# A change to a kernel

A Trainium2 kernel in raw Bass. Each change is traced through the code before it is run; then its result is given, and at the end why.

## The inputs

From the reference program:

~~~python
D_MODEL = 1024
BATCH = 1
SEQ = 512
DEPTH = 1
MLA_HEADS = 8
MLA_Q_LORA = 256
MLA_KV_LORA = 128
MLA_NOPE = 64
MLA_ROPE = 32
MLA_V = 64
MLA_QK = MLA_NOPE + MLA_ROPE
MLA_WIDTH = MLA_HEADS * MLA_V
ROPE_THETA = 10000.0
FOX_HEADS = 8
FOX_HEAD_DIM = 64
FOX_WIDTH = FOX_HEADS * FOX_HEAD_DIM
Q_BLOCK = 128
IN_SPLIT_SIZES = (MLA_Q_LORA, MLA_KV_LORA, MLA_ROPE, FOX_WIDTH, FOX_WIDTH, FOX_WIDTH, FOX_HEADS, D_MODEL, D_MODEL)
IN_COLS = MLA_Q_LORA + MLA_KV_LORA + MLA_ROPE + 3 * FOX_WIDTH + FOX_HEADS + 2 * D_MODEL
N_EXPERTS = 64
N_GROUPS = 8
TOPK_GROUPS = 4
TOP_K = 6
D_EXPERT = 256
D_SHARED = 256
ROUTED_SCALE = 2.5
EXPERT_BLOCK = 128
N_MOD = 6
NORM_EPS = 1e-6
NEG_INF = -1e30
HEAD_DIM = 64
H_NSA = 4
H_DIL = 6
H_SB = 6
DIL_PAIRS = ((128, 1), (512, 4), (2048, 16))
N_DIL_GROUPS = len(DIL_PAIRS)
H_PER_DIL = H_DIL // N_DIL_GROUPS
CMP_LEN = 32
CMP_STRIDE = 16
CMP_HIDDEN = 128
SEL_BLOCK = 64
SEL_TOPK = 16
WIN_NSA = 512
D_FF = 4 * D_MODEL
RMS_EPS = 1e-6
def setup_inputs(seed=0):
    out = dict(first_inputs(seed))
    for name, value in second_inputs(seed + 1).items():
        if name != "x":
            out[name + "_2"] = value
    return out
def setup_inputs(seed=0):
    import zlib
    import numpy as np
    out = dict(_drawn_inputs(seed))
    spreads = {}
    factors = {'g_mix_norm': 3.141,
     'g_q_lat': 8.0,
     'g_kv_lat': 6.682,
     'norm_mix_2': 4.624,
     'norm_mlp_2': 3.387,
     'qk_gain_nsa_2': 8.0,
     'qk_gain_dil_2': 8.0,
     'cmp_pe_2': 2.871}
    for name, (base, spread) in spreads.items():
        noise = np.random.default_rng([zlib.crc32(name.encode()), seed]).standard_normal(out[name].shape)
        drawn = base * np.exp(spread * noise) if base else spread * noise
        out[name] = jnp.asarray(drawn.astype(out[name].dtype))
    for name, factor in factors.items():
        out[name] = (out[name] * factor).astype(out[name].dtype)
    return out
~~~

## The kernel

This version passes the check below. Parts that the changes do not touch are left out, as marked.

~~~python
from contextlib import ExitStack, contextmanager
import concourse.bass as bass
from concourse import mybir
F32 = mybir.dt.float32
BF16 = mybir.dt.bfloat16
I32 = mybir.dt.int32
U32 = mybir.dt.uint32
ACT = mybir.ActivationFunctionType
ALU = mybir.AluOpType
AX = mybir.AxisListType
P = 128
S = 512
NT = S // P
D = 1024
KD = D // P
# ... lines 16 to 22 left out
E = 64
NG = 8
TOPG = 4
TOPK = 6
F = 256
BLOCKS = S * TOPK // P + E
# ... lines 29 to 34 left out
FF = 4 * D
class Chain:
    def __init__(self, eng, sem):
        self.eng, self.sem, self.base, self.n = eng, sem, 0, 0
# ... lines 39 to 42 left out
class Ctx:
    def __init__(self, nc, ctx):
        self.nc, self.ctx, self.stage_sems = nc, ctx, []
    def sem(self, name):
        self.stage_sems.append(self.nc.alloc_semaphore(name))
        return self.stage_sems[-1]
# ... lines 49 to 55 left out
    def sb(self, name, shape, dt=F32, ctx=None):
        return (ctx or self.ctx).enter_context(self.nc.sbuf_tensor(name, shape, dt))
    def dram(self, name, shape, dt=F32):
        return self.nc.dram_tensor(name, shape, dt).ap()
def bcast_rows(row, n):
    return row.broadcast_to([P, n])
def setup_stage(g, io):
    nc = g.nc
    with g.stage() as st:
# ... lines 65 to 76 left out
        NS = 6 * D // 512
# ... lines 78 to 80 left out
        def _(sp):
# ... lines 82 to 88 left out
            sp.dma_start(g.mod[:], bcast_rows(io["b_mod"], 6 * D)).then_inc(s_const, 16)
# ... lines 90 to 92 left out
            with sp.Fori(0, NS // 3 - 1) as i:
                for j in range(3):
                    sp.wait_ge(s_ps, 3 * i + j + 1)
                    sp.dma_start(w[:, j], wmod[:, :, bass.ds((3 * i + j + 3) * 512, 512)]).then_inc(s_w[j], 16)
# ... lines 97 to 101 left out
        def _(dve):
# ... lines 103 to 106 left out
            link(nc.vector.memset(g.ones[:], 1.0))
# ... lines 108 to 110 left out
            with dve.Fori(0, NS // 3) as i:
                for j in range(3):
                    dve.wait_ge(s_ps, 3 * i + j + 1)
                    m = g.mod[:, bass.ds((3 * i + j) * 512, 512)]
# ... lines 115 to 130 left out
def norm_stage(g, name, gain, hT, scale=None, shift=None, h_dram=None, out_x=None):
    nc = g.nc
    with g.stage() as st:
        h = g.x if out_x else g.sb(name + "_h", [P, NT, D], ctx=st)
        junk = g.sb(name + "_junk", [P, NT, D], ctx=st) if out_x else h
        gain_sb = g.sb(name + "_gain", [P, D], ctx=st)
# ... lines 137 to 141 left out
        s_t = g.sem(name + "_turned")
# ... lines 143 to 146 left out
        def _(sp):
            sp.dma_start(gain_sb[:], bcast_rows(gain, D)).then_inc(s_gain, 16)
            if h_dram is not None:
# ... lines 150 to 154 left out
        def _(act):
# ... lines 156 to 160 left out
            if not out_x:
                for t in range(NT):
                    act.wait_ge(s_t, 2 * t + 1)
                    nc.scalar.copy(hT[:, 0:4, t * P:t * P + P], g.ps[:, 2 * t, :].rearrange("p (k q) -> p k q", k=4))
        @block.vector
        def _(dve):
            link = Chain(dve, s_dve)
            dve.wait_ge(s_gain, 16)
            if scale is not None:
                link(nc.vector.scalar_tensor_tensor(gain_sb[:], scale, 1.0, gain_sb[:], ALU.add, ALU.mult))
            dve.wait_ge(s_sq, NT)
            nc.vector.tensor_scalar(stat[:, 1, :], stat[:, 0, :], 1.0 / D, EPS, ALU.mult, ALU.add).then_inc(s_ms, 1)
            dve.wait_ge(s_sq, NT + 1)
            link(nc.vector.reciprocal(stat[:, 1, :], stat[:, 2, :]))
            for t in range(NT):
                ins = nc.vector.scalar_tensor_tensor(h[:, t, :], g.x[:, t, :], stat[:, 1, t:t + 1], gain_sb[:],
                                                     ALU.mult, ALU.mult)
                if shift is not None:
# ... lines 179 to 181 left out
            if not out_x:
                for t in range(NT):
                    dve.wait_ge(s_t, 2 * t + 2)
                    nc.vector.tensor_copy(hT[:, 4:8, t * P:t * P + P],
                                          g.ps[:, 2 * t + 1, :].rearrange("p (k q) -> p k q", k=4))
        if not out_x:
            @block.tensor
            def _(pe):
                for t in range(NT):
                    pe.wait_ge(s_h, t + 1)
                    for half in range(2):
# ... lines 193 to 195 left out
                        tr.then_inc(s_t, 1)
def turn_stage(g, name, rows, width, cols, dram=None):
    nc = g.nc
    n = width // P
    with g.stage() as st:
        s_t = g.sem(name + "_turned")
        s_act = g.sem(name + "_act_evacuated")
        s_dve = g.sem(name + "_dve_evacuated")
        s_st = g.sem(name + "_stored")
        block = st.enter_context(nc.Block())
        if dram is not None:
            @block.sync
            def _(sp):
                for k in range(n):
                    sp.wait_ge((s_act, s_dve)[k % 2], k // 2 + 1)
                    sp.dma_start(dram[k * P:k * P + P, :], cols[:, k, :]).then_inc(s_st, 16)
                sp.wait_ge(s_st, 16 * n)
        @block.tensor
        def _(pe):
            for k in range(n):
# ... lines 216 to 219 left out
                tr.then_inc(s_t, 1)
        @block.scalar
        def _(act):
            for k in range(0, n, 2):
                act.wait_ge(s_t, k + 1)
                nc.scalar.copy(cols[:, k, :], g.ps[:, k % 8, :]).then_inc(s_act, 1)
        @block.vector
        def _(dve):
            for k in range(1, n, 2):
                dve.wait_ge(s_t, k + 1)
                nc.vector.tensor_copy(cols[:, k, :], g.ps[:, k % 8, :]).then_inc(s_dve, 1)
def project1_stage(g, io, hT, t1):
# ... lines 232 to 235 left out
    with g.stage() as st:
# ... lines 237 to 245 left out
        s_st = g.sem("fox_qk_stored")
# ... lines 247 to 268 left out
        def _(sp):
# ... lines 270 to 273 left out
            for side in range(2):
# ... lines 275 to 277 left out
                sp.dma_start(dst, qk[:, side]).then_inc(s_st, 16)
            sp.wait_ge(s_st, 32)
# ... lines 280 to 327 left out
def latent_stage(g, io, t1):
    nc = g.nc
    lat, rope = t1["lat"], t1["rope"]
    with g.stage() as st:
# ... lines 332 to 343 left out
        s_t = g.sem("latent_turned")
# ... lines 345 to 350 left out
        s_st = g.sem("kpe_and_forget_stored")
# ... lines 352 to 359 left out
        def _(sp):
# ... lines 361 to 364 left out
            sp.dma_start(t1["kpe_dram"], kpe[:, 0, :]).then_inc(s_st, 16)
            sp.wait_ge(s_k, 2)
            sp.dma_start(t1["fqa_dram"][:, 0, :], fg[:, 4, :]).then_inc(s_st, 16)
            sp.dma_start(t1["fqa_dram"][:, 1, :], fg[:, 3, :]).then_inc(s_st, 16)
            sp.dma_start(t1["fka_dram"][:, 0, :], fg[:, 3, :]).then_inc(s_st, 16)
            sp.dma_start(t1["fka_dram"][:, 1, :], fg[:, 5, :]).then_inc(s_st, 16)
            sp.wait_ge(s_st, 80)
        @block.scalar
        def _(act):
# ... lines 374 to 380 left out
            nc.scalar.activation(fg[:, 1, :], fg[:, 0, :], ACT.Exp).then_inc(s_acts, 1)
# ... lines 382 to 387 left out
        def _(dve):
# ... lines 389 to 409 left out
            link(nc.vector.scalar_tensor_tensor(fg[:, 0, :], t1["fl"][:], 0.0, fg[:, 2, :], ALU.min, ALU.subtract))
# ... lines 411 to 425 left out
            for k in range(3):
                dve.wait_ge(s_t, k + 1)
                nc.vector.tensor_copy(t1["latT"][:, k, :], g.ps[:, k, :])
        @block.tensor
        def _(pe):
            pe.wait_ge(s_n, NT)
            for k in range(3):
                for t in range(NT):
                    tr = nc.tensor.transpose(g.ps[:, k, t * P:t * P + P], lat[:, t, k * P:k * P + P], g.ident[:])
                tr.then_inc(s_t, 1)
def up_stage(g, io, t1):
    nc = g.nc
    MLA_SCALE = 96 ** -0.5
    with g.stage() as st:
# ... lines 440 to 453 left out
        s_st = g.sem("up_stored")
# ... lines 455 to 459 left out
        def _(sp):
# ... lines 461 to 468 left out
            sp.dma_start(t1["qn_dram"].rearrange("(t p) s -> p t s", p=P), qn[:]).then_inc(s_st, 16)
            sp.wait_ge(s_act, 8)
            sp.dma_start(t1["kn_dram"].rearrange("(t p) s -> p t s", p=P), kn[:]).then_inc(s_st, 16)
            sp.wait_ge(s_rot, 2)
            sp.dma_start(t1["qp_dram"].rearrange("(t p) s -> p t s", p=P), qp[:, :, 0, :]).then_inc(s_st, 16)
            sp.wait_ge(s_st, 48)
# ... lines 475 to 518 left out
def at_least(eng, sem, base, value):
    if not isinstance(base, int) or base + value > 0:
        eng.wait_ge(sem, base + value)
# ... lines 522 to 528 left out
def lagging(base, u, lag, drain):
    if (isinstance(base, int) and base == 0 and u < lag) or (drain and u >= lag):
        return None
    return (u - lag) % 8, u < lag
def fetch_heads(g, eng, heads, q, kk, q_parts, k_parts, s_qk, s_s):
    def fetch(head, j):
        for dst, parts in ((q, q_parts), (kk, k_parts)):
            r = 0
            for src, n, row in parts:
                eng.dma_start(dst[r:r + n, j, :], src[bass.ds(row(head), n), :]).then_inc(s_qk[j], 16)
# ... lines 539 to 545 left out
def attention_stage(g, name, heads, q_parts, k_parts, v, out, mask, stats=None):
# ... lines 547 to 549 left out
    with g.stage() as st:
# ... lines 551 to 554 left out
        stats = g.sb(name + "_stats", [P, 2, 4 * heads], ctx=st) if stats is None else stats
# ... lines 556 to 559 left out
        s_p = g.sem(name + "_probs_ready")
        s_t = g.sem(name + "_turned")
# ... lines 562 to 571 left out
        def _(pe):
            def body(i, base, drain):
                for u in range(8):
                    j, t = u // 4, u % 4
                    n = (t + 1) * P
                    if not drain:
                        if t == 0:
                            pe.wait_ge(s_qk[j], loads * i + loads)
                        at_least(pe, s_m, base, u - 3)
                        at_least(pe, s_p, base, u - 3)
# ... lines 582 to 586 left out
                    if (at := lagging(base, u, LT, drain)) is not None:
                        a = at[0]
                        at_least(pe, s_p, base, u - LT + 1)
                        at_least(pe, s_pt, base, u - LT - 1)
# ... lines 591 to 593 left out
                        tr.then_inc(s_t, 1)
                    if (at := lagging(base, u, LV, drain)) is not None:
                        a, head = at[0], 2 * i + at[0] // 4 - 2 * at[1]
                        at_least(pe, s_pt, base, u - LV + 1)
                        at_least(pe, s_od, base, u - LV - 1)
# ... lines 599 to 604 left out
        def _(act):
            def body(i, base, drain):
                for u in range(8):
                    n = (u % 4 + 1) * P
                    if not drain:
                        at_least(act, s_t, base, u - 3)
                        at_least(act, s_m, base, u + 1)
                        col = bass.ds(8 * i + u, 1)
                        nc.scalar.activation(p[:, u % 4, 0:n], g.ps[:, u % 4, 0:n], ACT.Exp, bias=stats[:, 0, col],
                                             accum_out=stats[:, 1, col]).then_inc(s_p, 1)
                    if (at := lagging(base, u, LT, drain)) is not None:
                        a = at[0]
                        at_least(act, s_t, base, u - LT + 1)
                        at_least(act, s_o, base, u - LT - 3)
# ... lines 619 to 623 left out
        def _(dve):
            def body(i, base, drain):
                for u in range(8):
                    if not drain:
                        at_least(dve, s_s, base, u + 1)
                        nc.vector.tensor_reduce(stats[:, 0, bass.ds(8 * i + u, 1)], g.ps[:, u % 4, 0:(u % 4 + 1) * P],
                                                AX.X, ALU.max, negate=True).then_inc(s_m, 1)
                    if (at := lagging(base, u, LV, drain)) is not None:
                        a, head = at[0], 2 * i + at[0] // 4 - 2 * at[1]
                        at_least(dve, s_p, base, u - LV + 1)
                        nc.vector.reciprocal(rl[:, a:a + 1], stats[:, 1, bass.ds(8 * i + u - LV, 1)]).then_inc(s_rl, 1)
                        at_least(dve, s_rl, base, u - LV + 1)
                        at_least(dve, s_o, base, u - LV + 1)
# ... lines 637 to 639 left out
def merge_stage(g, io, oT, gates, merged):
    nc = g.nc
    with g.stage() as st:
        w = g.sb("wo", [P, 2, 4, D], ctx=st)
# ... lines 644 to 666 left out
        def _(dve):
            link = Chain(dve, s_dve)
            for c in range(8):
                t, n = c // 2, c % 2
                dve.wait_ge(s_ps, c + 1)
                for j in range(2):
                    col = j * D + n * 512
# ... lines 674 to 680 left out
def add_product_stage(g, name, colsT, w_dram, kt, gate=None):
    nc = g.nc
    with g.stage() as st:
        w = g.sb(name + "_w", [P, kt, D], ctx=st)
# ... lines 685 to 702 left out
        def _(dve):
            link = Chain(dve, s_dve)
            for c in range(8):
# ... lines 706 to 708 left out
                if gate is None:
# ... lines 710 to 722 left out
def block1_mixer(g, io, dbg):
    nc = g.nc
    with ExitStack() as a:
        fq, fk = g.dram("fq_T", [HW, S]), g.dram("fk_T", [HW, S])
        fqa, fka = g.dram("fq_extra", [H1, 2, S]), g.dram("fk_extra", [H1, 2, S])
        qn, kn, qp, kpe = (g.dram(n, [r, S]) for n, r in (("qn_T", HW), ("kn_T", HW), ("qp_T", H1 * ROPE), ("kpe_T", ROPE)))
        t1 = {"fq_dram": fq, "fk_dram": fk, "fqa_dram": fqa, "fka_dram": fka, "qn_dram": qn, "kn_dram": kn,
              "qp_dram": qp, "kpe_dram": kpe}
        gates = t1["gates"] = g.sb("gates", [P, NT, 2 * D], ctx=a)
        with ExitStack() as b:
            t1["v_fox"] = g.sb("v_fox", [P, NT, HW], ctx=b)
            t1["v_mla"] = g.sb("v_mla", [P, NT, HW], ctx=b)
            with ExitStack() as c:
# ... lines 736 to 738 left out
                with ExitStack() as d:
                    hT = g.sb("h1T", [P, KD, S], ctx=d)
                    norm_stage(g, "mix1", io["g_mix_norm"], hT, scale=g.mod[:, D:2 * D], shift=g.mod[:, 0:D])
# ... lines 742 to 749 left out
            attention_stage(g, "mla", H1, [(qn, NOPE, lambda h: h * NOPE), (qp, ROPE, lambda h: h * ROPE)],
                            [(kn, NOPE, lambda h: h * NOPE), (kpe, ROPE, lambda h: h * 0)],
                            lambda b, h: t1["v_mla"][:, b, bass.ds(h * DH, DH)],
                            lambda t, h: o[:, t, bass.ds(h * DH, DH)], causal)
            fqa2, fka2 = fqa.rearrange("h r s -> (h r) s"), fka.rearrange("h r s -> (h r) s")
            attention_stage(g, "fox", H1, [(fq, DH, lambda h: h * DH), (fqa2, 2, lambda h: h * 2)],
                            [(fk, DH, lambda h: h * DH), (fka2, 2, lambda h: h * 2)],
                            lambda b, h: t1["v_fox"][:, b, bass.ds(h * DH, DH)],
                            lambda t, h: o[:, t, bass.ds(h * DH + HW, DH)], causal)
# ... lines 759 to 764 left out
            turn_stage(g, "mergeturn", merged, D, oT)
            add_product_stage(g, "out1", oT, io["w_out"][0], KD, gate=g.mod[:, 2 * D:3 * D])
def shared_stage(g, io, hT, acc):
    nc = g.nc
    with g.stage() as st:
        wg = g.sb("shg", [P, KD, F], ctx=st)
        wu = g.sb("shu", [P, KD, F], ctx=st)
        wd = g.sb("shd", [P, 2, D], ctx=st)
# ... lines 773 to 820 left out
def route_stage(g, io, hT, r):
    nc = g.nc
    with g.stage() as st:
# ... lines 824 to 834 left out
        oh = g.sb("onehot", [P, NT, TOPK, E], ctx=st)
        tmp = g.sb("route_tmp", [P, TOPK, E], ctx=st)
# ... lines 837 to 841 left out
        asg = g.sb("assignment_ids", [P, NT, TOPK], I32, ctx=st)
        lists = g.sb("row_lists", [P, BLOCKS + 4], I32, ctx=st)
        rb = g.sb("row_blocks", [BLOCKS + 4, P], I32, ctx=st)
        rbf = g.sb("row_blocks_f", [BLOCKS + 4, P], ctx=st)
# ... lines 846 to 858 left out
        NB = BLOCKS + 4
        @block.sync
        def _(sp):
# ... lines 862 to 870 left out
            sp.wait_ge(s_scat, 16 * NT * TOPK)
# ... lines 872 to 874 left out
        def _(pool):
# ... lines 876 to 878 left out
            for t in range(NT):
                for k in range(TOPK):
                    pool.indirect_dma_start(
                        r["row_asg"], bass.IndirectOffsetOnAxis(ap=r["dest"][:, t, k:k + 1], axis=0),
                        asg[:, t, k:k + 1], None).then_inc(s_scat, 16)
        @block.tensor
        def _(pe):
# ... lines 886 to 892 left out
            for t in range(NT):
                for b in range(t + 1):
                    mm = nc.tensor.matmul(g.ps[:, 4 + t, 0:E], g.tri[:] if b == t else g.ones[:], A[:, b, :],
                                          start=b == 0, stop=b == t)
                mm.then_inc(s_ps, 1)
            for b in range(NT):
                mm = nc.tensor.matmul(g.ps[:, 0, 0:E], g.ones[:], A[:, b, :], start=b == 0, stop=b == NT - 1)
# ... lines 900 to 908 left out
        def _(dve):
# ... lines 910 to 941 left out
            for t in range(NT):
                for k in range(TOPK):
# ... lines 944 to 947 left out
            v.memset(cnt[:, 4, :], 1.0).then_inc(s_A, 1)
            for t in range(NT):
                link(v.tensor_tensor(tmp[:], oh[:, t], sc[:, t, :].unsqueeze(1).broadcast_to([P, TOPK, E]), ALU.mult))
                link(v.tensor_reduce(r["gate"][:, t, :], tmp[:], AX.X, ALU.add))
                link(v.tensor_reduce(gsum[:, 0, t:t + 1], r["gate"][:, t, :], AX.X, ALU.add))
                link(v.reciprocal(gsum[:, 1, t:t + 1], gsum[:, 0, t:t + 1]))
                link(v.tensor_scalar(r["gate"][:, t, :], r["gate"][:, t, :], gsum[:, 1, t:t + 1], ROUTED_SCALE,
                                     ALU.mult, ALU.mult))
            dve.wait_ge(s_ps, 2 * NT + 1)
            link(v.tensor_copy(cnt[:, 0, :], g.ps[:, 0, 0:E]))
            link(v.tensor_scalar(cnt[:, 1, :], cnt[:, 0, :], 0.0, None, ALU.is_gt))
            for j in range(1, NT):
                link(v.scalar_tensor_tensor(cnt[:, 1, :], cnt[:, 0, :], float(P * j), cnt[:, 1, :], ALU.is_gt, ALU.add))
            link(v.tensor_tensor_scan(cnt[:, 2, :], cnt[:, 4, :], cnt[:, 1, :], 0.0, ALU.mult, ALU.add))
            link(v.tensor_tensor(cnt[:, 3, :], cnt[:, 2, :], cnt[:, 1, :], ALU.subtract))
            link(v.tensor_scalar(cnt[:, 3, :], cnt[:, 3, :], float(P), None, ALU.mult))
            for t in range(NT):
                link(v.tensor_tensor(row[:, t, :], g.ps[:, 4 + t, 0:E], cnt[:, 3, :], ALU.add))
                link(v.tensor_tensor(tmp[:], oh[:, t], row[:, t, :].unsqueeze(1).broadcast_to([P, TOPK, E]), ALU.mult))
                link(v.tensor_reduce(gf[:, t, 0:TOPK], tmp[:], AX.X, ALU.add))
                link(v.tensor_copy(r["dest"][:, t, :], gf[:, t, 0:TOPK]))
            v.tensor_copy(r["n_col"][:], cnt[:, 2, E - 1:E]).then_inc(s_dest, 1)
            link(v.tensor_scalar(be[:, 0:E], cnt[:, 2, :], g.iota[:, P:P + 1], None, ALU.is_le))
            link(v.tensor_reduce(be[:, E:E + 1], be[:, 0:E], AX.X, ALU.add))
            link(v.tensor_scalar(be[:, E:E + 1], be[:, E:E + 1], float(E - 1), None, ALU.min))
            v.tensor_copy(r["be_col"][:], be[:, E:E + 1]).then_inc(s_be, 1)
            dve.wait_ge(s_rb, 16)
            v.tensor_copy(rbf[:], rb[:]).then_inc(s_rbf, 1)
# ... lines 976 to 982 stand in the diff
    STEPS = BLOCKS + 4
    with g.stage() as st:
        wgu = g.sb("wgu", [P, R, KD, 2 * F], ctx=st)
        wd = g.sb("wd", [P, R, 2, D], ctx=st)
        idx = g.sb("row_index", [P, 2], I32, ctx=st)
        oidx = g.sb("out_index", [P, 2], U32, ctx=st)
        xg = g.sb("xg", [P, 2, D], ctx=st)
        xT = g.sb("xgT", [P, 2, KD, P], ctx=st)
        sg = g.sb("exp_sig", [P, F], ctx=st)
        h = g.sb("exp_h", [P, F], ctx=st)
        hT = g.sb("exp_hT", [P, 2, 2, P], ctx=st)
        y = g.sb("exp_y", [P, 2, D], ctx=st)
        s_w = [g.sem(f"expert_weights_loaded{i}") for i in range(R)]
# ... lines 996 to 1001 stand in the diff
        s_xd = g.sem("rows_turned_dve_copied")
        s_gu = g.sem("gate_up_ready")
        s_sg = g.sem("expert_sigmoid_ready")
        s_g = g.sem("expert_gate_ready")
        s_h = g.sem("expert_hidden_ready")
        s_ht = g.sem("hidden_turned")
        s_hc = g.sem("hidden_turned_copied")
        s_dn = g.sem("down_ready")
        s_ya = g.sem("y_act_copied")
        s_yd = g.sem("y_dve_copied")
        s_st = [g.sem(f"y_stored{i}") for i in range(2)]
        wg_d = io["w_exp_gate"][0].rearrange("e (k p) f -> e p k f", p=P)
        wu_d = io["w_exp_up"][0].rearrange("e (k p) f -> e p k f", p=P)
        wd_d = io["w_exp_down"][0].rearrange("e (k p) n -> e p k n", p=P)
        block = st.enter_context(nc.Block())
        def steps(eng, body, first_only=None):
            for u in range(R):
                body(u, u, True)
            with eng.Fori(1, STEPS // R) as i:
                for u in range(R):
                    body(R * i + u, u, False, i)
        def used_blocks(eng):
            return eng.value_load(r["n_col"][0:1, 0:1], min_val=24, max_val=BLOCKS)
        @block.sync
        def _(sp):
            used = used_blocks(sp)
            def fetch(b, u):
                e = sp.value_load(r["be_row"][0:1, bass.ds(b, 1)], min_val=0, max_val=E - 1)
                sp.dma_start(wgu[:, u, :, 0:F], wg_d[bass.ds(e, 1)].rearrange("a p k f -> p (a k) f")).then_inc(s_w[u], 16)
                sp.dma_start(wgu[:, u, :, F:2 * F], wu_d[bass.ds(e, 1)].rearrange("a p k f -> p (a k) f")).then_inc(s_w[u], 16)
                sp.dma_start(wd[:, u], wd_d[bass.ds(e, 1)].rearrange("a p k n -> p (a k) n")).then_inc(s_w[u], 16)
            def body(b, u, first, i=0):
                if first:
                    fetch(b, u)
                    return
                with sp.If(b < used):
                    sp.wait_ge(s_dn, b - 3)
                    fetch(b, u)
            steps(sp, body)
        @block.gpsimd
        def _(pool):
            used = used_blocks(pool)
            def gather(b, u, first, i=0):
                if not (first and u < 2):
                    pool.wait_ge(s_xt, b - 1)
                nc.gpsimd.tensor_copy(idx[:, u % 2:u % 2 + 1], r["row_tok"][:, bass.ds(b, 1)]).then_inc(s_i, 1)
# ... lines 1048 to 1054 stand in the diff
                nc.gpsimd.tensor_copy(oidx[:, u % 2:u % 2 + 1], r["row_asg_cols"][:, bass.ds(b - 4, 1)]).then_inc(s_oi, 1)
# ... lines 1056 to 1062 stand in the diff
                    return
                with pool.If(b < used + 4):
# ... lines 1065 to 1070 stand in the diff
        @block.tensor
        def _(pe):
            used = used_blocks(pe)
            def turn_rows(b, u, i, first):
                pe.wait_ge(s_x[u % 2], 32 * i + 16 * (u // 2) + 16)
                if not (first and u == 0):
                    pe.wait_ge(s_xa, b)
                    pe.wait_ge(s_xd, b)
                for k in range(KD):
                    tr = nc.tensor.transpose(g.ps[:, k // 4, (k % 4) * P:(k % 4) * P + P],
                                             xg[:, u % 2, k * P:k * P + P], g.ident[:])
                tr.then_inc(s_xt, 1)
            def down(b, u, first):
                o = (u - 1) % R
                pe.wait_ge(s_hc, b)
                if not (first and u == 1):
                    pe.wait_ge(s_ya, b - 1)
                    pe.wait_ge(s_yd, b - 1)
                for n in range(2):
                    for k in range(2):
                        mm = nc.tensor.matmul(g.ps[:, 5 + n, :], hT[:, o % 2, k, :], wd[:, o, k, n * 512:n * 512 + 512],
                                              start=k == 0, stop=k == 1)
                mm.then_inc(s_dn, 1)
            def step(b, u, first, i):
                pe.wait_ge(s_w[u], 48 * i + 48)
                pe.wait_ge(s_xa, b + 1)
                pe.wait_ge(s_xd, b + 1)
                if not (first and u < 2):
                    pe.wait_ge(s_h, b - 1)
# ... lines 1100 to 1122 left out
        def _(act):
# ... lines 1124 to 1127 left out
            def copy_y(b, u, first, i):
                o = (u - 1) % 2
                act.wait_ge(s_dn, b)
                if not (first and u < 3):
                    act.wait_ge(s_st[o], 32 * i + 16 * ((u - 3) // 2) + 16)
# ... lines 1133 to 1155 left out
        def _(dve):
# ... lines 1157 to 1160 left out
            def copy_y(b, u, first, i):
                o = (u - 1) % 2
                dve.wait_ge(s_dn, b)
                if not (first and u < 3):
                    dve.wait_ge(s_st[o], 32 * i + 16 * ((u - 3) // 2) + 16)
# ... lines 1166 to 1188 left out
def combine_stage(g, r, acc, gate_f):
    nc = g.nc
    with g.stage() as st:
        yk = g.sb("yk", [P, 3, NT, D], ctx=st)
        s_y = [g.sem(f"y_loaded{i}") for i in range(3)]
        s_used = g.sem("y_added")
        s_dve = g.sem("combine_dve_steps")
        block = st.enter_context(nc.Block())
        @block.sync
        def _(sp):
            for k in range(TOPK):
                if k >= 3:
                    sp.wait_ge(s_used, 4 * (k - 2))
                sp.dma_start(yk[:, k % 3], r["y"][k * S:k * S + S, :].rearrange("(t p) d -> p t d", p=P)).then_inc(s_y[k % 3], 16)
        @block.vector
        def _(dve):
            link = Chain(dve, s_dve)
            for k in range(TOPK):
                dve.wait_ge(s_y[k % 3], 16 * (k // 3) + 16)
                for t in range(NT):
                    if k:
                        dve.wait_ge(s_used, 4 * (k - 1) + t + 1)
                    nc.vector.scalar_tensor_tensor(acc[:, t, :], yk[:, k % 3, t, :], r["gate"][:, t, k:k + 1],
                                                   acc[:, t, :], ALU.mult, ALU.add).then_inc(s_used, 1)
            for t in range(NT):
                dve.wait_ge(s_used, 4 * (TOPK - 1) + t + 1)
                link(nc.vector.tensor_tensor(acc[:, t, :], acc[:, t, :], gate_f, ALU.mult))
                nc.vector.tensor_tensor(g.x[:, t, :], g.x[:, t, :], acc[:, t, :], ALU.add)
def moe(g, io, dbg):
# ... lines 1218 to 1224 stand in the diff
             "row_asg_cols": g.sb("row_asg_cols", [P, BLOCKS + 4], U32, ctx=a),
             "row_tok": g.sb("row_tok", [P, BLOCKS + 4], I32, ctx=a)}
        acc = g.sb("moe_acc", [P, NT, D], ctx=a)
        with ExitStack() as b:
            hT = g.sb("h2T", [P, KD, S], ctx=b)
            norm_stage(g, "ffn1", io["g_ffn_norm"], hT, scale=g.mod[:, 4 * D:5 * D], shift=g.mod[:, 3 * D:4 * D],
                       h_dram=r["h"])
            shared_stage(g, io, hT, acc)
            route_stage(g, io, hT, r)
        expert_stage(g, io, r)
        combine_stage(g, r, acc, g.mod[:, 5 * D:6 * D])
def project2_stage(g, io, hT, p2):
    nc = g.nc
    w_in = io["w_in_2"][0].rearrange("(k p) n -> p k n", p=P)
    slabs = [(c, min(512, W2 - c)) for c in range(0, W2, 512)]
    with g.stage() as st:
        w = g.sb("win2", [P, 3, KD, 512], ctx=st)
        s_w = [g.sem(f"win2_loaded{i}") for i in range(3)]
        s_ps = g.sem("proj2_ready")
        s_act = g.sem("proj2_act_evacuated")
        s_dve = g.sem("proj2_dve_evacuated")
        block = st.enter_context(nc.Block())
        @block.sync
        def _(sp):
            for s, (c, width) in enumerate(slabs):
                if s >= 3:
                    sp.wait_ge(s_ps, 4 * (s - 2))
                sp.dma_start(w[:, s % 3, :, 0:width], w_in[:, :, c:c + width]).then_inc(s_w[s % 3], 16)
# ... lines 1253 to 1328 left out
def compressed_stage(g, io, kvT, qT, o_c):
# ... lines 1330 to 1332 left out
    with g.stage() as st:
# ... lines 1334 to 1362 left out
        s_x = g.sem("cmp_exponentials_ready")
        s_p = g.sem("cmp_probs_ready")
        s_t = g.sem("cmp_turned")
# ... lines 1366 to 1382 left out
        def _(pe):
# ... lines 1384 to 1399 left out
            pe.wait_ge(s_p, 1)
            for b in range(4):
                for i in range(4 * b, 4 * b + 4):
                    tr = nc.tensor.transpose(g.ps[0:N, b, (i % 4) * P:(i % 4) * P + P], p[:, i, :], g.ident[:])
                tr.then_inc(s_t, 1)
# ... lines 1405 to 1412 left out
        def _(act):
# ... lines 1414 to 1418 left out
            nc.scalar.activation(p[:], p[:], ACT.Exp).then_inc(s_x, 1)
            for b in range(4):
                act.wait_ge(s_t, b + 1)
                nc.scalar.copy(pT[:, 4 * b:4 * b + 4, :], g.ps[0:N, b, :].rearrange("p (i q) -> p i q", q=P)).then_inc(s_tc, 1)
        @block.vector
        def _(dve):
# ... lines 1425 to 1443 left out
            link(v.tensor_tensor(kc[:, 2, :], kc[:, 1, :], kc[:, 1, :], ALU.mult))
            link(v.tensor_reduce(ms[:, 0:1], kc[:, 2, :], AX.X, ALU.add))
            v.tensor_scalar(ms[:, 1:2], ms[:, 0:1], 1.0 / DH, EPS, ALU.mult, ALU.add).then_inc(s_ms, 1)
            dve.wait_ge(s_rt, 1)
            link(v.reciprocal(ms[:, 3:4], ms[:, 2:3]))
            v.scalar_tensor_tensor(kc[:, 0, :], kc[:, 1, :], ms[:, 3:4], gain[:], ALU.mult, ALU.mult).then_inc(s_kn, 1)
            dve.wait_ge(s_kt, 1)
            v.tensor_copy(kcT[0:DH, 0:N], g.ps[0:DH, 4, 0:N]).then_inc(s_kc, 1)
            dve.wait_ge(s_s, 1)
            for h in range(H_NSA):
                ins = v.tensor_tensor(p[:, 4 * h:4 * h + 4, :], g.ps[:, 5, 4 * h * N:4 * (h + 1) * N].rearrange("p (i n) -> p i n", n=N),
                                      mk[:, 1, :, 0:N], ALU.add)
            link(ins)
            link(v.tensor_reduce(m[:, 0, :], p[:], AX.X, ALU.max))
            v.tensor_tensor(p[:], p[:], m[:, 0, :].unsqueeze(2).broadcast_to([P, 16, N]), ALU.subtract).then_inc(s_e, 1)
            dve.wait_ge(s_x, 1)
            for h in range(H_NSA):
                ins = v.tensor_tensor(p[:, 4 * h:4 * h + 4, :], p[:, 4 * h:4 * h + 4, :], mk[:, 0, :, 0:N], ALU.mult)
            link(ins)
            link(v.tensor_reduce(m[:, 1, :], p[:], AX.X, ALU.add))
            link(v.tensor_scalar(m[:, 1, :], m[:, 1, :], 1e-30, None, ALU.max))
            link(v.reciprocal(m[:, 2, :], m[:, 1, :]))
            v.tensor_tensor(p[:], p[:], m[:, 2, :].unsqueeze(2).broadcast_to([P, 16, N]), ALU.mult).then_inc(s_p, 1)
            for b in range(2):
                dve.wait_ge(s_o, b + 1)
                v.tensor_copy(o_c[:, 8 * b:8 * b + 8, :], g.ps[:, 6 + b, :].rearrange("p (i d) -> p i d", d=DH))
def stick_stage(g, heads, q_parts, k_parts, v, out, mask):
    nc = g.nc
    LT, LV = 3, 5
# ... lines 1473 to 1481 stand in the diff
        s_qk = [g.sem(f"sb_qk_loaded{i}") for i in range(2)]
        s_s = g.sem("sb_scores_ready")
        s_ab = g.sem("sb_abs_ready")
        s_ex = g.sem("sb_exp_ready")
        s_ln = g.sem("sb_log_ready")
        s_sp = g.sem("sb_softplus_ready")
        s_su = g.sem("sb_sums_ready")
        s_x = g.sem("sb_exponents_ready")
        s_p = g.sem("sb_weights_ready")
        s_t = g.sem("sb_turned")
        s_pt = g.sem("sb_turned_copied")
        s_o = g.sem("sb_values_ready")
        s_od = g.sem("sb_out_done")
        s_one = g.sem("sb_ones_ready")
        loads = 16 * (len(q_parts) + len(k_parts))
        block = st.enter_context(nc.Block())
        @block.sync
        def _(sp):
            fetch_heads(g, sp, heads, q, kk, q_parts, k_parts, s_qk, s_s)
        @block.tensor
        def _(pe):
            def body(i, base, drain):
                for u in range(8):
                    j, t = u // 4, u % 4
                    n = (t + 1) * P
                    if not drain:
                        if t == 0:
                            pe.wait_ge(s_qk[j], loads * i + loads)
                        at_least(pe, s_ab, base, u - 3)
                        at_least(pe, s_x, base, u - 3)
                        mk, first = mask(i, t)
                        nc.tensor.matmul(g.ps[:, u % 4, 0:n], q[:, j, t * P:t * P + P], kk[:, j, 0:n],
                                         start=True, stop=False)
                        nc.tensor.matmul(g.ps[:, u % 4, first:n], g.identb[:], mk,
                                         start=False, stop=True).then_inc(s_s, 1)
                    if (at := lagging(base, u, LT, drain)) is not None:
                        a = at[0]
                        at_least(pe, s_p, base, u - LT + 1)
                        at_least(pe, s_pt, base, u - LT - 1)
                        for b in range(a % 4 + 1):
                            tr = nc.tensor.transpose(g.ps[:, 4 + a % 2, b * P:b * P + P], p[:, a % 4, b * P:b * P + P],
                                                     g.ident[:])
                        tr.then_inc(s_t, 1)
                    if (at := lagging(base, u, LV, drain)) is not None:
                        a, head = at[0], 2 * i + at[0] // 4 - 2 * at[1]
                        at_least(pe, s_pt, base, u - LV + 1)
                        at_least(pe, s_od, base, u - LV - 1)
                        for b in range(a % 4 + 1):
                            mm = nc.tensor.matmul(g.ps[:, 6 + a % 2, 0:DH], pt[:, a % 4, b, :], v(b, head),
                                                  start=b == 0, stop=b == a % 4)
                        mm.then_inc(s_o, 1)
            turns(pe, heads, body)
# ... lines 1534 to 1555 stand in the diff
            nc.vector.memset(ones[:], 1.0).then_inc(s_one, 1)
            dve.wait_ge(s_one, 1)
# ... lines 1558 to 1574 stand in the diff
                        at_least(dve, s_o, base, u - LT - 3)
# ... lines 1576 to 1581 stand in the diff
                        nc.vector.tensor_copy(out(a % 4, head), g.ps[:, 6 + a % 2, 0:DH]).then_inc(s_od, 1)
            turns(dve, heads, body)
def gather_heads_stage(g, o_c, o_nsa, o_dil, stats, gates, cat):
    nc = g.nc
    with g.stage() as st:
        lse = g.sb("lse", [P, 24], ctx=st)
        tmp = g.sb("gated", [P, 2, H_NSA, DH], ctx=st)
        al = g.sb("alpha", [P, 3, 8], ctx=st)
        mx = g.sb("lse_max", [P, 3, 8], ctx=st)
        s_ln = g.sem("log_sums_ready")
        s_e = g.sem("lse_exponents_ready")
        s_x = g.sem("lse_exponentials_ready")
        s_dve = g.sem("gather_dve_steps")
        block = st.enter_context(nc.Block())
        @block.scalar
        def _(act):
            nc.scalar.activation(lse[:], stats[:, 1, :], ACT.Ln).then_inc(s_ln, 1)
            act.wait_ge(s_e, 1)
            nc.scalar.activation(al[:], al[:], ACT.Exp).then_inc(s_x, 1)
        @block.vector
        def _(dve):
            link = Chain(dve, s_dve)
            v = nc.vector
            dve.wait_ge(s_ln, 1)
            link(v.tensor_tensor(lse[:], lse[:], stats[:, 0, :], ALU.subtract))
            link(v.tensor_tensor(mx[:, 0, :], lse[:, 0:8], lse[:, 8:16], ALU.max))
            link(v.tensor_tensor(mx[:, 0, :], mx[:, 0, :], lse[:, 16:24], ALU.max))
            v.tensor_tensor(al[:], lse[:].rearrange("p (g a) -> p g a", a=8), mx[:, 0:1, :].broadcast_to([P, 3, 8]),
                            ALU.subtract).then_inc(s_e, 1)
            for t in range(NT):
                gt = gates[:, t, :].rearrange("p (h b) -> p h b", b=3)
                c3 = cat[:, t, 0:256].rearrange("p (h d) -> p h d", d=DH)
                branches = [o_c[:].rearrange("p (h t) d -> p t h d", t=NT)[:, t]]
# ... lines 1615 to 1622 left out
            dve.wait_ge(s_x, 1)
# ... lines 1624 to 1637 left out
def mlp_up_stage(g, io, hT, u):
# ... lines 1639 to 1641 left out
    with g.stage() as st:
# ... lines 1643 to 1649 left out
        def _(sp):
            for j in range(2):
                sp.dma_start(w[:, j], w_up[:, :, j * 512:j * 512 + 512]).then_inc(s_w[j], 16)
            with sp.Fori(1, NS // 2) as i:
                for j in range(2):
                    sp.wait_ge(s_ps, 8 * i - 4 + 4 * j)
                    sp.dma_start(w[:, j], w_up[:, :, bass.ds((2 * i + j) * 512, 512)]).then_inc(s_w[j], 16)
        @block.tensor
        def _(pe):
            def body(i, base):
                for j in range(2):
                    pe.wait_ge(s_w[j], 16 * i + 16)
                    for m in range(4):
                        c = 4 * j + m
                        at_least(pe, s_sq, base, c - 7)
# ... lines 1665 to 1672 left out
        def _(act):
            with act.Fori(0, NS // 2) as i:
                for c in range(8):
                    act.wait_ge(s_ps, 8 * i + c + 1)
                    dst = u[:, bass.ds(8 * i + c, 1), :].rearrange("p a s -> p (a s)")
                    nc.scalar.activation(dst, g.ps[:, c, :], ACT.Relu).then_inc(s_re, 1)
        @block.vector
        def _(dve):
            with dve.Fori(0, NS // 2) as i:
                for c in range(8):
                    dve.wait_ge(s_re, 8 * i + c + 1)
                    dst = u[:, bass.ds(8 * i + c, 1), :].rearrange("p a s -> p (a s)")
                    nc.vector.tensor_tensor(dst, dst, dst, ALU.mult).then_inc(s_sq, 1)
def mlp_down_stage(g, io, u, out):
# ... lines 1687 to 1689 left out
    with g.stage() as st:
# ... lines 1691 to 1693 left out
        s_x = g.sem("x_ready")
# ... lines 1695 to 1698 left out
        def _(sp):
# ... lines 1700 to 1704 left out
            for n in range(2):
                sp.wait_ge(s_x, NT * n + NT)
# ... lines 1707 to 1719 left out
        def _(dve):
            for n in range(2):
                for t in range(NT):
                    dve.wait_ge(s_ps, NT * (4 * n + 3) + t + 1)
                    xs = g.x[:, t, n * 512:n * 512 + 512]
                    nc.vector.tensor_tensor(xs, g.ps[:, 4 * n + t, :], xs, ALU.add).then_inc(s_x, 1)
def block2(g, io, dbg, out):
    colsT = g.dram("heads_T", [N_COLS * DH, S])
    with ExitStack() as a:
# ... lines 1729 to 1735 left out
        with ExitStack() as b:
            cols = g.sb("cols2", [P, N_COLS // 2, S], ctx=b)
            with ExitStack() as c:
                qk = g.sb("qk2", [P, NT, N_COLS * DH], ctx=c)
                heads2_stage(g, io, p2, qk, gates)
                turn_stage(g, "heads2", qk, N_COLS * DH, cols, dram=colsT)
# ... lines 1742 to 1749 left out
        for j, (nm, kh) in enumerate((("sel", K_SEL), ("win", K_WIN))):
            attention_stage(g, nm, H_NSA, [(colsT, DH, lambda h: (h + Q_NSA) * DH), (aq, 2, lambda h: (h + H_DIL) * 2)],
                            [(colsT, DH, lambda h, kh=kh: h * 0 + kh * DH), (ak, 2, lambda h: h * 0)],
                            lambda b, h, j=j: p2[:, b, C2_KV + (3 + 2 * j) * DH:C2_KV + (4 + 2 * j) * DH],
                            lambda t, h, j=j: o_nsa[:, t, bass.ds(h * DH + 256 * j, DH)], causal)
        attention_stage(g, "dil", H_DIL, [(colsT, DH, lambda h: (h + Q_DIL) * DH), (aq, 2, lambda h: h * 2)],
                        [(colsT, DH, lambda h: (h + K_DIL) * DH), (ak, 2, lambda h: h * 0)],
                        lambda b, h: p2[:, b, bass.ds(h * DH + C2_B + 768, DH)],
                        lambda t, h: o_dil[:, t, bass.ds(h * DH, DH)],
                        lambda i, t: (g.mask[:, bass.ds(i + 2, 1), 384 - t * P:512].rearrange("p a s -> p (a s)"), 0),
                        stats=stats)
        stick_stage(g, H_SB, [(colsT, DH, lambda h: (h + Q_SB) * DH)], [(colsT, DH, lambda h: (h + K_SB) * DH)],
                    lambda b, h: p2[:, b, bass.ds(h * DH + C2_C + 768, DH)],
                    lambda t, h: cat[:, t, bass.ds(h * DH + 384, DH)],
# ... lines 1764 to 1780 left out
def build(nc, io, out, dbg={}, upto=9):
    with ExitStack() as ctx:
        g = Ctx(nc, ctx)
        g.ps = ctx.enter_context(nc.psum_tensor("ps", [P, 8, 512], F32))
        g.x = g.sb("x", [P, NT, D])
# ... lines 1786 to 1788 left out
        g.ones = g.sb("ones", [P, P])
# ... lines 1790 to 1792 left out
        with ExitStack() as b1:
            g.mod = g.sb("mod", [P, 6 * D], ctx=b1)
# ... lines 1795 to 1812 left out
def constants():
# ... lines 1814 to 1818 left out
    mask = np.stack([np.where(m, 0, NEG) for m in keep], axis=1).astype(f)
    freq = np.power(f(10000.0), -(np.arange(16, dtype=f) / f(16)))
    rope = np.stack([freq[np.arange(P) % 16], np.where(np.arange(P) % 32 < 16, -1, 1)], axis=1).astype(f)
    iota = np.concatenate([np.broadcast_to(np.arange(P), (P, P)), np.arange(P)[:, None] + P * np.arange(8)[None]], axis=1).astype(f)
    slopes = np.exp2(f(-8.0) * np.arange(1, 11, dtype=f) / f(10)).astype(f)
    t = np.arange(S, dtype=f)
    alibi_q = np.stack([-slopes[:, None] * t, np.broadcast_to(slopes[:, None], (10, S))], axis=1).astype(f)
    alibi_k = np.stack([np.ones(S), t]).astype(f)
    ends = 16 * np.arange(32) + 31
    alibi_c = np.stack([np.ones(32), ends]).astype(f)
    tok = np.arange(S).reshape(NT, P).T[:, :, None]
    seen = ((tok >= ends) & (np.arange(32) < N_CMP))
    cmp_mask = np.stack([seen.astype(f), np.where(seen, 0, NEG).astype(f)], axis=1)
    return {"const_ident": np.eye(P, dtype=f), "const_tri": np.triu(np.ones((P, P), f), 1), "const_mask": mask,
            "const_rope": rope, "const_iota": iota, "const_alibi_q": alibi_q.reshape(20, S), "const_alibi_k": alibi_k,
            "const_alibi_c": alibi_c, "const_cmp_mask": cmp_mask.astype(f),
            "const_assignments": (np.arange(TOPK * S, dtype=np.int32).reshape(TOPK, NT, P).transpose(2, 1, 0)).copy(),
            "const_pad_rows": TOPK * S + np.arange((BLOCKS + 4) * P, dtype=np.int32)[:, None]}
def kernel(**inputs):
# ... lines 1838 to 1846 left out
    out = nc.dram_tensor("out_0", (S, D), F32, kind="ExternalOutput").ap()
    build(nc, io, out)
    r = _run(nc, [arrays], core_ids=[0])
    return r.results[0]["out_0"].reshape(1, S, D)
~~~

## The check

Each version is built for the chip and then run in the instruction-level simulator with its race detector on. The run must end, and the outputs must be finite and agree with the reference within bounds. A version can fail by a data race, a semaphore race, a deadlock, NaN or inf, wrong values, a read of memory that it has not written, or a refusal by the build. The simulator fills memory that was never written with NaN and refuses most reads of bytes that still belong to an earlier tile.

## Change 1, to the kernel above

~~~diff
--- before.py
+++ after.py
@@ -976,7 +976,9 @@
             dve.wait_ge(s_ps, 2 * NT + 2)
             link(v.tensor_copy(lists[:], g.ps[:, 1, 0:NB]))
             v.tensor_copy(r["row_asg_cols"][:], lists[:])
-            v.tensor_scalar(r["row_tok"][:], lists[:], S - 1, None, ALU.bitwise_and)
+            link(v.tensor_scalar(r["row_tok"][:], lists[:], S - 1, None, ALU.bitwise_and))
+            link(v.tensor_scalar(lists[:], lists[:], float(TOPK * S), 4096.0, ALU.is_ge, ALU.mult))
+            v.tensor_tensor(r["row_tok"][:], r["row_tok"][:], lists[:], ALU.add)
 def expert_stage(g, io, r):
     nc = g.nc
     R = 4
@@ -996,6 +998,7 @@
         s_i = g.sem("row_index_ready")
         s_oi = g.sem("out_index_ready")
         s_seen = g.sem("index_seen")
+        s_zero = g.sem("row_buffers_zeroed")
         s_x = [g.sem(f"rows_gathered{i}") for i in range(2)]
         s_xt = g.sem("rows_turned")
         s_xa = g.sem("rows_turned_act_copied")
@@ -1048,7 +1051,8 @@
                 pool.wait_ge(s_i, b + 1)
                 pool.sem_inc(s_seen, 1)
                 pool.indirect_dma_start(xg[:, u % 2, :], None, r["h"],
-                                        bass.IndirectOffsetOnAxis(ap=idx[:, u % 2:u % 2 + 1], axis=0)).then_inc(s_x[u % 2], 16)
+                                        bass.IndirectOffsetOnAxis(ap=idx[:, u % 2:u % 2 + 1], axis=0),
+                                        bounds_check=S - 1, oob_is_err=False).then_inc(s_x[u % 2], 16)
             def scatter(b, u):
                 pool.wait_ge(s_ya, b - 3)
                 pool.wait_ge(s_yd, b - 3)
@@ -1056,7 +1060,8 @@
                 pool.wait_ge(s_oi, b - 3)
                 pool.sem_inc(s_seen, 1)
                 pool.indirect_dma_start(r["y"], bass.IndirectOffsetOnAxis(ap=oidx[:, u % 2:u % 2 + 1], axis=0),
-                                        y[:, u % 2, :], None).then_inc(s_st[u % 2], 16)
+                                        y[:, u % 2, :], None, bounds_check=TOPK * S - 1,
+                                        oob_is_err=False).then_inc(s_st[u % 2], 16)
             def body(b, u, first, i=0):
                 if first:
                     gather(b, u, first, i)
@@ -1065,6 +1070,8 @@
                     scatter(b, u)
                 with pool.If(b < used + 1):
                     gather(b, u, first, i)
+            nc.gpsimd.memset(xg[:], 0.0).then_inc(s_zero, 1)
+            pool.wait_ge(s_zero, 1)
             steps(pool, body)
             pool.wait_ge(s_st[0], ((used + 1) >> 1) * 16)
             pool.wait_ge(s_st[1], (used >> 1) * 16)
@@ -1218,7 +1225,7 @@
     with ExitStack() as a:
         r = {"row_asg": g.dram("row_assignments", [(BLOCKS + 4) * P, 1], I32), "be_dram": g.dram("be_d", [BLOCKS + 4, 1], I32),
              "n_dram": g.dram("n_d", [1, 1], I32), "h": g.dram("h2_rows", [S, D]),
-             "y": g.dram("y_rows", [TOPK * S + (BLOCKS + 4) * P, D]),
+             "y": g.dram("y_rows", [TOPK * S, D]),
              "be_row": g.sb("be_row", [1, BLOCKS + 4], I32, ctx=a), "be_col": g.sb("be_col", [P, 1], I32, ctx=a),
              "n_col": g.sb("n_col", [P, 1], I32, ctx=a), "gate": g.sb("gate6", [P, NT, TOPK], ctx=a),
              "dest": g.sb("dest6", [P, NT, TOPK], U32, ctx=a),
@@ -1473,9 +1480,9 @@
     with g.stage() as st:
         q = g.sb("sb_q", [DH, 2, S], ctx=st)
         kk = g.sb("sb_k", [DH, 2, S], ctx=st)
-        la = g.sb("sb_log", [P, 2, S], ctx=st)
+        la = g.sb("sb_log", [P, 4, S], ctx=st)
         sp_ = g.sb("sb_softplus", [P, 2, S], ctx=st)
-        su = g.sb("sb_sums", [P, 2, S], ctx=st)
+        su = g.sb("sb_sums", [P, 4, S], ctx=st)
         ones = g.sb("sb_ones", [P, S], ctx=st)
         p = g.sb("sb_p", [P, 4, S], ctx=st)
         pt = g.sb("sb_pt", [P, 4, NT, P], ctx=st)
@@ -1534,22 +1541,26 @@
         @block.scalar
         def _(act):
             def body(i, base, drain):
-                for u in range(8):
-                    if not drain:
-                        z, l = g.ps[:, u % 4, 0:(u % 4 + 1) * P], la[:, u % 2, 0:(u % 4 + 1) * P]
+                if drain:
+                    return
+                for first in (0, 4):
+                    places = range(first, first + 4)
+                    for u in places:
+                        z, l = g.ps[:, u % 4, 0:(u % 4 + 1) * P], la[:, u % 4, 0:(u % 4 + 1) * P]
                         at_least(act, s_s, base, u + 1)
-                        at_least(act, s_sp, base, u - 1)
+                        at_least(act, s_sp, base, u - 3)
                         nc.scalar.activation(l, z, ACT.Abs).then_inc(s_ab, 1)
                         at_least(act, s_ab, base, u + 1)
                         nc.scalar.activation(l, l, ACT.Exp, scale=-1.0).then_inc(s_ex, 1)
+                    for u in places:
+                        l = la[:, u % 4, 0:(u % 4 + 1) * P]
                         at_least(act, s_ex, base, u + 1)
                         nc.scalar.activation(l, l, ACT.Ln, bias=1.0).then_inc(s_ln, 1)
-                    if (at := lagging(base, u, 1, drain)) is not None:
-                        a = at[0]
-                        n = (a % 4 + 1) * P
-                        at_least(act, s_x, base, u)
-                        at_least(act, s_t, base, u - 4)
-                        nc.scalar.activation(p[:, a % 4, 0:n], su[:, a % 2, 0:n], ACT.Exp).then_inc(s_p, 1)
+                    for u in places:
+                        n = (u % 4 + 1) * P
+                        at_least(act, s_x, base, u + 1)
+                        at_least(act, s_t, base, u - 3)
+                        nc.scalar.activation(p[:, u % 4, 0:n], su[:, u % 4, 0:n], ACT.Exp).then_inc(s_p, 1)
             turns(act, heads, body)
         @block.vector
         def _(dve):
@@ -1558,17 +1569,6 @@
             def body(i, base, drain):
                 for u in range(8):
                     n = (u % 4 + 1) * P
-                    if not drain:
-                        z = g.ps[:, u % 4, 0:n]
-                        s, c = sp_[:, u % 2, 0:n], su[:, u % 2, 0:n]
-                        at_least(dve, s_ln, base, u + 1)
-                        nc.vector.scalar_tensor_tensor(s, z, 0.0, la[:, u % 2, 0:n], ALU.max, ALU.add).then_inc(s_sp, 1)
-                        at_least(dve, s_sp, base, u + 1)
-                        at_least(dve, s_p, base, u - 1)
-                        nc.vector.tensor_tensor_scan(c[:, ::-1], ones[:, 0:n], s[:, ::-1], 0.0, ALU.mult,
-                                                     ALU.add).then_inc(s_su, 1)
-                        at_least(dve, s_su, base, u + 1)
-                        nc.vector.tensor_tensor(c, z, c, ALU.subtract).then_inc(s_x, 1)
                     if (at := lagging(base, u, LT, drain)) is not None:
                         a = at[0]
                         at_least(dve, s_t, base, u - LT + 1)
@@ -1576,6 +1576,17 @@
                         nc.vector.tensor_copy(pt[:, a % 4, 0:a % 4 + 1, :],
                                               g.ps[:, 4 + a % 2, 0:(a % 4 + 1) * P].rearrange("p (b s) -> p b s", s=P)
                                               ).then_inc(s_pt, 1)
+                    if not drain:
+                        z = g.ps[:, u % 4, 0:n]
+                        s, c = sp_[:, u % 2, 0:n], su[:, u % 4, 0:n]
+                        at_least(dve, s_ln, base, u + 1)
+                        nc.vector.scalar_tensor_tensor(s, z, 0.0, la[:, u % 4, 0:n], ALU.max, ALU.add).then_inc(s_sp, 1)
+                        at_least(dve, s_sp, base, u + 1)
+                        at_least(dve, s_p, base, u - 3)
+                        nc.vector.tensor_tensor_scan(c[:, ::-1], ones[:, 0:n], s[:, ::-1], 0.0, ALU.mult,
+                                                     ALU.add).then_inc(s_su, 1)
+                        at_least(dve, s_su, base, u + 1)
+                        nc.vector.tensor_tensor(c, z, c, ALU.subtract).then_inc(s_x, 1)
                     if (at := lagging(base, u, LV, drain)) is not None:
                         a, head = at[0], 2 * i + at[0] // 4 - 2 * at[1]
                         at_least(dve, s_o, base, u - LV + 1)
~~~

### Trace

1. The hunks, in order.
 - Route tail: `row_tok` gets a link, `lists` becomes 4096 for padding entries, and the two are added.
 - Expert stage: new semaphore `s_zero`.
 - Gather: `bounds_check=S - 1`, into `xg`.
 - Scatter: `bounds_check=TOPK * S - 1`, onto `r["y"]`.
 - Pool: memset of all of `xg` with `s_zero`, plus a wait.
 - DRAM `y_rows` shrinks to 3072 rows.
 - Stick stage: `la` and `su` grow from 2 to 4 slots.
 - ScalarE body: regrouped into fours (Abs+Exp, Ln, final Exp), with the final Exp's lag of 1 removed and the drain turn returning at once.
 - VectorE body: the softplus/scan/subtract part moves behind the `pt` copy but stays ahead of the `out` copy.

2. Route arithmetic. Real assignments are 0..3071; padding rows start at `TOPK * S` = 3072 (`const_pad_rows`). For entry 700: 700 & 511 = 188; 700 >= 3072 gives 0; `row_tok` = 188. For entry 3072: 3072 & 511 = 0, flag 1 * 4096, sum 4096, beyond 511. Everything stays far below 2^24, so VectorE's fp32 compute is exact.

3. Does the in-place write of `lists` overtake the unlinked `row_asg_cols` copy that reads it? The copy comes first, then the linked `bitwise_and`, whose completion is waited for before `lists` is rewritten. The Trainium skill says VectorE's queue is strict FIFO and that the next op starts after the pipe drains, so the copy has read its input. The add then reads `row_tok` and `lists`, both linked. It is the last instruction of the stage's vector block and its reader is in the next stage; the end of the stage is where the previous unlinked write was published too.

4. Gather. Skipped padding rows leave the `xg` slot as it was. Is that memory written? `memset(xg[:], 0.0)` covers both slots on GpSimd, in SBUF, which is legal, and `pool.wait_ge(s_zero, 1)` precedes the first gather DMA. TensorE reads slot 0 only after `s_x[0]` >= 16, behind that DMA. Later padding rows hold old finite rows. Rows are independent through the expert product, and padding results go nowhere. This closes.

5. Scatter. Padding `oidx` >= 3072 exceeds 3071 and is dropped. Rows 0..3071 are each named by one assignment, and `combine_stage` reads k*512..k*512+511 up to k=5, exactly 3072 rows. The smaller `y` is fully written. The semaphore count per DMA is unchanged.

6. Stick space: `la` and `su` each add 2*512*4 = 4096 bytes per partition, 8 KiB in all. The total cannot be formed from the printed lines.

7. Stick slots. `la[u%4]` is rewritten by Abs u after `s_sp >= u-3`, i.e. item u-4 was consumed. `su[u%4]` is rewritten by scan u after `s_p >= u-3`, i.e. Exp of u-4. `p[u%4]` is rewritten after `s_t >= u-3`. `sp_[u%2]` is read only by VectorE's scan and subsequent work waits on `s_su`. Score bank u%4 is rewritten after `s_ab` and `s_x` reach u-3. The reuse distances hold.

8. Progress, first turn (base 0, LT=3, LV=5). TensorE issues scores 0..3, the last before transpose 0. ScalarE runs Abs 0..3 (`s_s` 4), Ln 0..3, then Exp 0 at `s_x` 1. VectorE runs main parts 0, 1, 2; at u=3 it needs `s_t` 1, given by transpose 0 after `s_p` 1. Main 3 follows, `s_x` = 4, `s_p` = 4.

9. Second group, items 4..7. Abs 7 needs `s_s` 8, so TensorE must finish its place 6. There transpose 3 needs `s_p` 4 and `s_pt` 2. VectorE at u=4 copies item 1 into `pt` before waiting for `s_ln` 5, so `s_pt` = 2. Value 1 needs `s_pt` 2 and `s_od` >= 6-5-1 = 0, no wait. Score 7 issues, needing `s_x` 4. Ln 4..7 follow and VectorE's mains 4..7 run. Value copies follow at the tails of u=5, 6, 7: items 0, 1, 2, so `s_od` = 3 when u=7 ends. This turn goes through.

10. Third group, items 8..11 (i=1). The printed `8 * i + u` indexing in the sibling stage and the two heads per turn give base 8; `turns` itself is left out. Can ScalarE reach Ln 8? Its order is Abs 8, 9, 10, 11, with Abs 11 waiting at `at_least(act, s_s, base, u + 1)`, i.e. `s_s` >= 12, and only then the Ln loop.

11. `s_s` 12 comes from score 11 on TensorE, place u=3 of that turn. Ahead of it on the same queue is place u=2: score 10, transpose 7, then value 5 with `at_least(pe, s_od, base, u - LV - 1)` = 8+2-6 = 4. It needs four `out` copies, because value 5 reuses bank 7 that item 3 filled.

12. The fourth increment of `s_od` is item 3's copy, done by VectorE at place a+5 = 8, which is u=0 of turn 1. In the new order that place runs: `pt` copy of item 5, then `at_least(dve, s_ln, base, u + 1)` = 9 with the main part, and only afterwards the `out` copy. So `s_od` stays at 3 until `s_ln` reaches 9.

13. The ring: VectorE at main 8 waits `s_ln` 9 (Ln 8); Ln 8 is behind Abs 11 on ScalarE; Abs 11 waits `s_s` 12; score 11 is behind value 5 on TensorE; value 5 waits `s_od` 4; that copy is behind main 8 on VectorE. Could any other increment fill a link? `s_od` is raised once per `out` copy, `s_s` once per score pair, `s_ln` once per Ln. None does. Before the change Ln 8 directly followed Abs 8 and its first Exp, needing no score later than score 8, so the ring was open. The moved `pt` copy covers `s_pt` but leaves `s_od` behind.

14. Forecast: the MoE part appears sound, its riskiest read being skipped `xg` rows, covered by the memset and its wait. The stick stage should stop in its second turn on every schedule, with TensorE, ScalarE and VectorE each waiting on the next. A hang is expected, with no earlier certain fault found.

Verdict before the run: it deadlocks (chance of passing: 4 in 100).

### Result

The version deadlocked.

~~~text
DeadlockException: Deadlock detected!
simulate(): machine quiescent with 10 timeline(s) still parked — deadlock:
  Core 0: PE waits for DVE, DVE waits for ACT, ACT waits for PE.
  The program has branches, so an instruction said to be still to come may never run.
  Core 0: PE is stuck at I-8373 (Matmult, kernel.py:1537): sb_out_done (Sem113) is 3 and must be >= 4. DVE I-8815 (TensorCopy, kernel.py:1593) would add 1, but comes 6 instructions after I-8804, where DVE is stuck; 12 more instructions would add to it.
  Core 0: DVE is stuck at I-8804 (TensorScalarPtr, kernel.py:1583): sb_log_ready (Sem105) is 8 and must be >= 9. ACT I-8645 (Activation, kernel.py:1558) would add 1, but comes 4 instructions after I-8640, where ACT is stuck; 7 more instructions would add to it.
  Core 0: ACT is stuck at I-8640 (EventSemaphore, just before kernel.py:1552): sb_scores_ready (Sem102) is 11 and must be >= 12. PE I-8288 (Matmult, kernel.py:1522) adds 1 on each pass of its loop, and PE is stuck in that loop at I-8373; 7 more instructions would add to it.
  Core 0: PL is stuck at I-9012 (EventSemaphore, just before kernel.py:53): barrier_Pool_Activation_PE_DVE_SP_gather (Sem96) is 0 and must be >= 4. SP I-9009 (Drain) would add 1, but comes 11 instructions after I-10405, where SP is stuck; 55 more instructions would add to it.
  Core 0: SP is stuck at I-10405 (FusedRegOps, just before kernel.py:538): sb_scores_rea
~~~

## Trying a fix

Steps 11 to 13 found this ring: sb_out_done 3 of 4 (PE), sb_log_ready 8 of 9 (DVE), sb_scores_ready 11 of 12 (ACT). The SP line is cut. The `out` copy must precede the main part; the regrouped ScalarE order can then stay.

~~~diff
--- before.py
+++ after.py
@@ -1577,4 +1577,8 @@
                                               g.ps[:, 4 + a % 2, 0:(a % 4 + 1) * P].rearrange("p (b s) -> p b s", s=P)
                                               ).then_inc(s_pt, 1)
+                    if (at := lagging(base, u, LV, drain)) is not None:
+                        a, head = at[0], 2 * i + at[0] // 4 - 2 * at[1]
+                        at_least(dve, s_o, base, u - LV + 1)
+                        nc.vector.tensor_copy(out(a % 4, head), g.ps[:, 6 + a % 2, 0:DH]).then_inc(s_od, 1)
                     if not drain:
                         z = g.ps[:, u % 4, 0:n]
@@ -1588,8 +1592,4 @@
                         at_least(dve, s_su, base, u + 1)
                         nc.vector.tensor_tensor(c, z, c, ALU.subtract).then_inc(s_x, 1)
-                    if (at := lagging(base, u, LV, drain)) is not None:
-                        a, head = at[0], 2 * i + at[0] // 4 - 2 * at[1]
-                        at_least(dve, s_o, base, u - LV + 1)
-                        nc.vector.tensor_copy(out(a % 4, head), g.ps[:, 6 + a % 2, 0:DH]).then_inc(s_od, 1)
             turns(dve, heads, body)
 def gather_heads_stage(g, o_c, o_nsa, o_dil, stats, gates, cat):
~~~

At item 8, VectorE copies outputs through item 3 before waiting for `s_ln` 9. Value 3 belongs to TensorE's place 8, whose waits earlier work meets. So `s_od` reaches 4, score 11 issues, and Ln 8 can run. Every later group of four repeats this pattern, and the drain needs only finished exponentials. Counts and space stay unchanged. The remaining risk is a race or a wrong MoE value that the deadlock hid. Chance of passing: 91 in 100.

The patched version passed the check.

The run confirms the patched order in the simulator; it was not run on a chip. The patch cures the ring and keeps the regrouping. It gives up an overlap: main part u now also waits for value u-5. "The drain needs only finished exponentials" is false: TensorE's places there also wait on `s_pt` and `s_od`, and VectorE's on `s_t` and `s_o`. No other printed place needs the same mend.

## Why change 1 failed

The deciding rule comes from the code: an increment on an in-order queue cannot be reached while an earlier wait on that queue is unmet. Before the change the late `out` copy was safe because ScalarE gave each Ln in its own place, asking for no later item's score. A chip would hang too (not run): its ScalarE and VectorE queues are strict FIFO, its matmuls keep program order, and the debugging page of the Trainium skill names an unsatisfiable set of semaphore waits as a cause of hangs.

The trace in hindsight. Steps 10 to 13 decided it, and they hold. Step 10 rested on the left-out `turns` for base 8; the counts in the message bear that base out. Steps 4 and 5 rest partly on how an out-of-bounds row of an indirect DMA is skipped, and step 6 could form no space total; the patched version keeps both changes and passes, so neither point stands against it in the simulator. Step 3 overstates one reason: the VectorE page of the Trainium skill also has a next op that is not held start before the pipe is empty. Its conclusion rests on the in-order queue and on the wait for the linked op behind the copy. The trace named no second fault, and the run showed none.

To carry over. When one engine's loop is regrouped so that several items pass one phase before the next phase begins, take the last item's first wait and follow it through every in-order queue, checking that each increment it needs stands ahead of any wait on the delayed phase of that same group, slot-release copies at the end of a step included. A wait on an earlier group's phase does no harm. Run this through the second turn as well as the first: here the first turn goes through, and the ring closes over places 8 to 11.
